# Warm-up matmuls at the head of each layer, and reordered evacuation, splitting and GLA-finish steps across the tensor, scalar and vector engines

A Trainium2 kernel in raw Bass, reviewed for correctness before it was run.

## The reference

~~~python
import math
import jax, jax.numpy as jnp
from jax import lax
import numpy as np
D_MODEL = 1024
BATCH = 1
SEQ = 256
DEPTH = 2
CHUNK = 64
EPS = 1e-6
PLE_DIM = 256
BRANCH_W = 512
N_BRANCH = 3
GLA_HEADS = 4
GLA_DK = 64
GLA_DV = 128
GLA_RANK = 16
GLA_TAU = 16.0
SB_HEADS = 8
SB_HD = 64
SB_QBLOCK = 128
SWA_QHEADS = 8
SWA_KVHEADS = 2
SWA_GROUP = SWA_QHEADS // SWA_KVHEADS
SWA_HD = 64
SWA_WINDOW = 128
SWA_NCHUNKS = SWA_WINDOW // CHUNK
REL_BUCKETS = 32
REL_MAX_DIST = 128
D_FF = 4 * D_MODEL
IN_SPLITS = (
    GLA_HEADS * GLA_DK,
    GLA_HEADS * GLA_DK,
    GLA_HEADS * GLA_DV,
    GLA_HEADS * GLA_DV,
    GLA_RANK,
    SB_HEADS * SB_HD,
    SB_HEADS * SB_HD,
    SB_HEADS * SB_HD,
    SWA_QHEADS * SWA_HD,
    SWA_KVHEADS * SWA_HD,
    SWA_KVHEADS * SWA_HD,
    N_BRANCH * D_MODEL,
)
IN_WIDTH = sum(IN_SPLITS)
kernel_name = "hybrid_gla_stickbreak_swa_block"
def rms_norm(x, g):
    xf = x.astype(jnp.float32)
    y = xf * lax.rsqrt(jnp.mean(xf * xf, axis=-1, keepdims=True) + EPS)
    return (y * g.astype(jnp.float32)).astype(x.dtype)
def t5_bucket(rel):
    half = REL_BUCKETS // 2
    max_exact = half // 2
    ret = jnp.where(rel > 0, half, 0)
    n = jnp.abs(rel)
    nf = jnp.maximum(n, 1).astype(jnp.float32)
    large = max_exact + (jnp.log(nf / max_exact) / math.log(REL_MAX_DIST / max_exact)
                         * (half - max_exact)).astype(jnp.int32)
    large = jnp.minimum(large, half - 1)
    return ret + jnp.where(n < max_exact, n, large)
def gla_mixer(q, k, v, r, a_lr, w_a2, b_a, gn_g):
    B, S, _ = q.shape
    nC = S // CHUNK
    f32 = jnp.float32
    def heads(t, d):
        return t.astype(f32).reshape(B, nC, CHUNK, GLA_HEADS, d).transpose(0, 3, 1, 2, 4)
    log_alpha = jax.nn.log_sigmoid((a_lr @ w_a2 + b_a).astype(f32)) / GLA_TAU
    qh = heads(q, GLA_DK) * GLA_DK ** -0.5
    kh = heads(k, GLA_DK)
    vh = heads(v, GLA_DV)
    bcum = jnp.cumsum(heads(log_alpha, GLA_DK), axis=3)
    b_last = bcum[:, :, :, -1:, :]
    q_dec = qh * jnp.exp(bcum)
    k_dec = kh * jnp.exp(-bcum)
    causal = jnp.tril(jnp.ones((CHUNK, CHUNK), dtype=bool))
    a_intra = jnp.where(causal, jnp.einsum('bhnik,bhnjk->bhnij', q_dec, k_dec), 0.0)
    o_intra = jnp.einsum('bhnij,bhnjv->bhniv', a_intra, vh)
    d_state = jnp.einsum('bhnck,bhncv->bhnkv', kh * jnp.exp(b_last - bcum), vh)
    chunk_decay = jnp.exp(b_last[:, :, :, 0, :])
    def step(state, inp):
        dec, ds = inp
        return dec[..., None] * state + ds, state
    s0 = jnp.zeros((B, GLA_HEADS, GLA_DK, GLA_DV), f32)
    _, s_before = lax.scan(step, s0, (jnp.moveaxis(chunk_decay, 2, 0), jnp.moveaxis(d_state, 2, 0)))
    s_before = jnp.moveaxis(s_before, 0, 2)
    o = o_intra + jnp.einsum('bhnck,bhnkv->bhncv', q_dec, s_before)
    mu = jnp.mean(o, axis=-1, keepdims=True)
    var = jnp.var(o, axis=-1, keepdims=True)
    o = (o - mu) * lax.rsqrt(var + EPS)
    o = o.transpose(0, 2, 3, 1, 4).reshape(B, S, GLA_HEADS * GLA_DV) * gn_g.astype(f32)
    return (jax.nn.silu(r.astype(f32)) * o).astype(q.dtype)
def stick_breaking_mixer(q, k, v):
    B, S, _ = q.shape
    f32 = jnp.float32
    scale = SB_HD ** -0.5
    qh = q.reshape(B, S, SB_HEADS, SB_HD).transpose(0, 2, 1, 3)
    kh = k.reshape(B, S, SB_HEADS, SB_HD).transpose(0, 2, 1, 3)
    vh = v.reshape(B, S, SB_HEADS, SB_HD).transpose(0, 2, 1, 3).astype(f32)
    n_blk = S // SB_QBLOCK
    q_blocks = qh.reshape(B, SB_HEADS, n_blk, SB_QBLOCK, SB_HD).transpose(2, 0, 1, 3, 4)
    key_pos = jnp.arange(S)
    def one_block(args):
        q_blk, blk = args
        q_pos = blk * SB_QBLOCK + jnp.arange(SB_QBLOCK)
        z = jnp.einsum('bhqd,bhkd->bhqk', q_blk, kh, preferred_element_type=f32) * scale
        past = key_pos[None, :] < q_pos[:, None]
        log_beta = jnp.where(past, jax.nn.log_sigmoid(z), -jnp.inf)
        log_keep = jnp.where(past, jax.nn.log_sigmoid(-z), 0.0)
        between = lax.cumsum(log_keep, axis=3, reverse=True) - log_keep
        w = jnp.exp(log_beta + between)
        return jnp.einsum('bhqk,bhkd->bhqd', w, vh)
    o = lax.map(one_block, (q_blocks, jnp.arange(n_blk)))
    return o.transpose(1, 0, 3, 2, 4).reshape(B, S, SB_HEADS * SB_HD).astype(q.dtype)
def swa_mixer(q, k, v, sinks, rel_bias):
    B, S, _ = q.shape
    nC = S // CHUNK
    kw = SWA_NCHUNKS * CHUNK
    f32 = jnp.float32
    qh = q.reshape(B, nC, CHUNK, SWA_KVHEADS, SWA_GROUP, SWA_HD)
    kh = k.reshape(B, nC, CHUNK, SWA_KVHEADS, SWA_HD)
    vh = v.reshape(B, nC, CHUNK, SWA_KVHEADS, SWA_HD)
    pad = ((0, 0), (SWA_NCHUNKS - 1, 0), (0, 0), (0, 0), (0, 0))
    kp = jnp.pad(kh, pad)
    vp = jnp.pad(vh, pad)
    kb = jnp.concatenate([kp[:, i:i + nC] for i in range(SWA_NCHUNKS)], axis=2)
    vb = jnp.concatenate([vp[:, i:i + nC] for i in range(SWA_NCHUNKS)], axis=2)
    logits = jnp.einsum('bnqkgd,bnjkd->bkgnqj', qh, kb, preferred_element_type=f32) * SWA_HD ** -0.5
    q_off = jnp.arange(CHUNK)
    k_off = jnp.arange(kw) - (SWA_NCHUNKS - 1) * CHUNK
    bucket = t5_bucket(k_off[None, :] - q_off[:, None])
    bias = rel_bias.astype(f32)[bucket].transpose(2, 0, 1).reshape(SWA_KVHEADS, SWA_GROUP, 1, CHUNK, kw)
    key_chunk = jnp.arange(nC)[:, None] + (jnp.arange(kw) // CHUNK)[None, :] - (SWA_NCHUNKS - 1)
    valid = (key_chunk >= 0)[:, None, :]
    logits = jnp.where(valid, logits + bias, -jnp.inf)
    sink = sinks.astype(f32).reshape(SWA_KVHEADS, SWA_GROUP, 1, 1, 1)
    m = jnp.maximum(jnp.max(logits, axis=-1, keepdims=True), sink)
    e = jnp.exp(logits - m)
    probs = e / (jnp.sum(e, axis=-1, keepdims=True) + jnp.exp(sink - m))
    o = jnp.einsum('bkgnqj,bnjkd->bnqkgd', probs, vb.astype(f32))
    return o.reshape(B, S, SWA_QHEADS * SWA_HD).astype(q.dtype)
def setup_inputs(seed: int = 0) -> dict:
    key = jax.random.key(seed)
    ks = jax.random.split(key, 18)
    f32 = jnp.float32
    def nrm(k, shape, scale):
        return jax.random.normal(k, shape, f32) * scale
    return {
        "x": nrm(ks[0], (BATCH, SEQ, D_MODEL), 1.0),
        "p": nrm(ks[1], (DEPTH, BATCH, SEQ, PLE_DIM), 1.0),
        "norm_mix": 1.0 + nrm(ks[2], (DEPTH, D_MODEL), 0.05),
        "w_in": nrm(ks[3], (DEPTH, D_MODEL, IN_WIDTH), D_MODEL ** -0.5),
        "w_a2": nrm(ks[4], (DEPTH, GLA_RANK, GLA_HEADS * GLA_DK), GLA_RANK ** -0.5),
        "b_a": nrm(ks[5], (DEPTH, GLA_HEADS * GLA_DK), 0.1),
        "gla_norm": 1.0 + nrm(ks[6], (DEPTH, GLA_HEADS * GLA_DV), 0.05),
        "sinks": nrm(ks[7], (DEPTH, SWA_QHEADS), 1.0),
        "rel_bias": nrm(ks[8], (REL_BUCKETS, SWA_QHEADS), 0.5),
        "w_branch": nrm(ks[9], (DEPTH, N_BRANCH, BRANCH_W, D_MODEL), BRANCH_W ** -0.5),
        "w_out": nrm(ks[10], (DEPTH, D_MODEL, D_MODEL), D_MODEL ** -0.5),
        "norm_mlp": 1.0 + nrm(ks[11], (DEPTH, D_MODEL), 0.05),
        "w_up": nrm(ks[12], (DEPTH, D_MODEL, D_FF), D_MODEL ** -0.5),
        "w_down": nrm(ks[13], (DEPTH, D_FF, D_MODEL), D_FF ** -0.5),
        "norm_ple": 1.0 + nrm(ks[14], (DEPTH, D_MODEL), 0.05),
        "w_ple": nrm(ks[15], (DEPTH, PLE_DIM, D_MODEL), PLE_DIM ** -0.5),
        "w_ple_gate": nrm(ks[16], (DEPTH, D_MODEL, D_MODEL), D_MODEL ** -0.5),
        "norm_final": 1.0 + nrm(ks[17], (D_MODEL,), 0.05),
    }
def reference(x, p, norm_mix, w_in, w_a2, b_a, gla_norm, sinks, rel_bias, w_branch, w_out,
              norm_mlp, w_up, w_down, norm_ple, w_ple, w_ple_gate, norm_final):
    split_at = [int(c) for c in np.cumsum(IN_SPLITS)[:-1]]
    for i in range(DEPTH):
        h = rms_norm(x, norm_mix[i])
        (qa, ka, va, ra, a_lr, qb, kb, vb, qc, kc, vc, gate_logits) = jnp.split(h @ w_in[i], split_at, axis=-1)
        o_gla = gla_mixer(qa, ka, va, ra, a_lr, w_a2[i], b_a[i], gla_norm[i])
        o_sb = stick_breaking_mixer(qb, kb, vb)
        o_swa = swa_mixer(qc, kc, vc, sinks[i], rel_bias)
        gates = jax.nn.sigmoid(gate_logits.astype(jnp.float32))
        merged = (gates[..., :D_MODEL] * (o_gla @ w_branch[i, 0])
                  + gates[..., D_MODEL:2 * D_MODEL] * (o_sb @ w_branch[i, 1])
                  + gates[..., 2 * D_MODEL:] * (o_swa @ w_branch[i, 2]))
        x = x + (merged.astype(x.dtype) @ w_out[i]).astype(x.dtype)
        h = rms_norm(x, norm_mlp[i])
        u = jax.nn.relu(h @ w_up[i])
        x = x + ((u * u) @ w_down[i]).astype(x.dtype)
        h = rms_norm(x, norm_ple[i])
        x = x + ((p[i] @ w_ple[i]) * jax.nn.sigmoid(h @ w_ple_gate[i])).astype(x.dtype)
    return rms_norm(x, norm_final)
_drawn_inputs = setup_inputs
def setup_inputs(seed=0):
    import zlib
    import numpy as np
    out = dict(_drawn_inputs(seed))
    spreads = {}
    factors = {'b_a': 3.446, 'gla_norm': 2.852, 'sinks': 8.0, 'norm_ple': 6.916}
    for name, (base, spread) in spreads.items():
        noise = np.random.default_rng([zlib.crc32(name.encode()), seed]).standard_normal(out[name].shape)
        drawn = base * np.exp(spread * noise) if base else spread * noise
        out[name] = __import__('jax').numpy.asarray(drawn.astype(out[name].dtype))
    for name, factor in factors.items():
        out[name] = (out[name] * factor).astype(out[name].dtype)
    return out
~~~

## The kernel before

This version passed the check below.

Parts that the change does not touch are left out, as marked.

~~~python
import math
from contextlib import ExitStack
import numpy as np
import concourse.bass as bass
from concourse import mybir
F32 = mybir.dt.float32
F32R = mybir.dt.float32r
I32 = mybir.dt.int32
ALU = mybir.AluOpType
ACT = mybir.ActivationFunctionType
AX = mybir.AxisListType
P = 128
D, S, DEPTH = 1024, 256, 2
DT = D // P
RB = S // P
CHUNK, NC = 64, S // 64
EPS = 1e-6
PLE = 256
BW = 512
BT = BW // P
FF = 4 * D
FT = FF // P
REL_BUCKETS, REL_MAX = 32, 128
SPLITS = dict(qa=256, ka=256, va=512, ra=512, alr=16, qb=512, kb=512, vb=512, qc=512, kc=128, vc=128, gate=3 * D)
# ... lines 25 to 28 left out
IN_WIDTH = _c
RANK = 16
SCALE = 64 ** -0.5
TAU = 16.0
MASKED = -3e38
UNITS = []
UNIT_OF = {}
def _add(name, *units):
    UNIT_OF[name] = len(UNITS)
    UNITS.extend(units)
def _cols(matrix, sub, kt, first, width, step):
# ... lines 40 to 51 left out
_add("ple", ("w_ple", None, 0, PLE // P, 0, D))
_add("pleg", *_cols("w_ple_gate", None, DT, 0, D, 256))
U = len(UNITS)
KIND = [max((n for n in UNIT_OF if UNIT_OF[n] <= u), key=lambda n: UNIT_OF[n]) for u in range(U)]
WITHIN = [u - UNIT_OF[KIND[u]] for u in range(U)]
DOWN_K = FT // DT
ROW_MAJOR = ("va", "vb")
BY_VECTOR = ("qa", "ka", "branch0", "branch1", "branch2", "out", "up", "down", "pleg")
GROUPS = []
for _u in range(U):
    _k = KIND[_u]
    if _k == "ple" or (_k == "down" and WITHIN[_u] % DOWN_K != DOWN_K - 1):
        continue
    _e = "vector" if _k in BY_VECTOR else "scalar"
    if _k.startswith("branch"):
        GROUPS += [(_u, 2 * WITHIN[_u], _e), (_u, 2 * WITHIN[_u] + 1, _e)]
    elif _k == "down":
        GROUPS.append((_u, WITHIN[_u] // DOWN_K, _e))
    else:
        GROUPS.append((_u, WITHIN[_u], _e))
G = len(GROUPS)
ENDS = [1 + KIND[u].startswith("branch") + 3 * (KIND[u] == "ple") for u in range(U)]
DONE = [sum(ENDS[:u + 1]) for u in range(U)]
GROUPS_OF = {u: [g for g in range(G) if GROUPS[g][0] == u] for u in range(U)}
GROUP_DONE = [DONE[GROUPS[g][0]] - (g != GROUPS_OF[GROUPS[g][0]][-1]) for g in range(G)]
ORDINAL = [sum(1 for h in range(g + 1) if GROUPS[h][2] == GROUPS[g][2]) for g in range(G)]
N_FREED = {e: sum(1 for g in GROUPS if g[2] == e) for e in ("scalar", "vector")}
RAW = 3
SPLIT = 3
BANKS = 2
V_BA, V_GLA, V_MLP, V_PLE, V_MIX, V_SINK = 0, 2, 6, 14, 22, 30
NV = 38
TURNED = 30
VECTORS = ((V_BA, 2, "b_a"), (V_GLA, 4, "gla_norm"), (V_MLP, 8, "norm_mlp"), (V_PLE, 8, "norm_ple"), (V_MIX, 8, "norm_mix"))
ROUNDS = 4
TILE = 384
SPLIT_FIRST = [UNIT_OF["out"] + n for n in range(3)] + [10, 11]
WIN_LOGITS = [10, 13, 17, 21]
WIN_TURN = [12, 15, 19, 23]
WIN_OUT = [13, 16, 20, 24]
STICK_LOGITS = [14, 18, 22, 27]
STICK_BETWEEN = [16, 20, 24, 29]
STICK_OUT = [17, 21, 25, 30]
# ... lines 95 to 104 left out
WIN = 192
RELS = 320
C_ID, C_TRI, C_SB, C_GLA, C_SCAN = 0, 128, 256, 384, 512
C_KEEP = 768
C_WIN, C_HOT = 768, 768 + WIN
C_ALL = C_HOT + RELS
def constants():
# ... lines 112 to 116 left out
    c[:, C_GLA:C_GLA + P] = (a // CHUNK == b // CHUNK) & (a <= b)
    c[:, C_SCAN:C_SCAN + S] = (np.arange(S) % CHUNK != 0)[None]
    key = np.arange(WIN)[None, :] - CHUNK
    seen = (key // CHUNK <= a // CHUNK) & (key // CHUNK >= a // CHUNK - 1)
# ... lines 121 to 131 left out
def build(nc, A, out):
    with ExitStack() as ctx:
        region = None
        def sb(name, shape, dt=F32, where=None):
            return (where or ctx).enter_context(nc.sbuf_tensor(name, shape, dt))
        def sem(name):
            return ctx.enter_context(nc.semaphore(name))
        pair = [ctx.enter_context(nc.psum_tensor(f"pair{j}", [P, 2, 512], F32)) for j in range(4)]
        M = [pair[b // 2][:, b % 2, :] for b in range(6)]
# ... lines 141 to 226 left out
        toep_dram = nc.dram_tensor("toeplitz", (8, RELS), F32, kind="Internal").ap()
# ... lines 228 to 266 left out
        def _(sp):
# ... lines 268 to 287 left out
            s = sig["products_done"]
            sp.wait_ge(s.sem, s.past(DEPTH, DONE[UNIT_OF["ple"] - 1]))
            sp.dma_start(fin_g[:], A["norm_final"].unsqueeze(0).broadcast_to([P, D])).then_inc(load_fin, 16)
            for n in range(2 * RB):
# ... lines 292 to 297 left out
        def _(pe):
            def three(dst, hi, lo, m_hi, m_lo, start, stop):
                nc.tensor.matmul(dst, hi, m_hi, start=start, stop=False, skip_group_check=True)
                nc.tensor.matmul(dst, hi, m_lo, start=False, stop=False, skip_group_check=True)
                return nc.tensor.matmul(dst, lo, m_hi, start=False, stop=stop, skip_group_check=True)
            def mm(dst, lhsT, rhs, start=True, stop=True):
                return nc.tensor.matmul(dst, lhsT, rhs, start=start, stop=stop, skip_group_check=True)
            pe.wait_ge(load_ident, 16)
# ... lines 306 to 311 left out
            pe.wait_ge(load_vec, 16 * len(VECTORS))
            nc.tensor.transpose(M[4][:, 0:DEPTH * TURNED], vec_rows[:], ident[0:DEPTH * TURNED, 0:DEPTH * TURNED]).then_inc(setup_pe, 1)
            pe.wait_ge(load_rel, 32)
            mm(M[5][0:8, 0:RELS], rel_w[:], set_c[0:REL_BUCKETS, WIN:WIN + RELS]).then_inc(setup_pe, 1)
            with pe.Fori(0, DEPTH) as i:
                def mean_of_squares(n):
# ... lines 318 to 327 left out
                def unit(u):
# ... lines 329 to 337 left out
                    elif kind.startswith("branch"):
                        b = int(kind[-1])
                        a_hi, a_lo = o_hi[b], o_lo[b]
                        if n == 0:
                            on(pe, f"o_lo_ready{b}", i, 1 if b == 0 else ROUNDS)
                    elif kind == "down":
                        a_hi, a_lo = u_hi, u_lo
                    elif kind == "ple":
                        a_hi, a_lo = p_hi, p_lo
                        on(pe, "p_hi_ready", i, 1)
                        on(pe, "p_lo_ready", i, 1)
                    groups = GROUPS_OF[u]
                    for j in range(w // 256):
                        if kind == "ple":
                            dst = M[j]
                        else:
                            g = groups[j] if groups else GROUPS_OF[u + DOWN_K - 1 - n % DOWN_K][0]
                            dst = ring[g % BANKS]
                            if kind != "down" or n % DOWN_K == 0:
# ... lines 357 to 362 left out
                        for k in range(kt):
                            if j == 0 and n == 0:
                                if k % 2:
                                    pass
                                elif kind == "qa":
                                    before(pe, "x_lo_ready", i, 8 + k // 2 + 1)
                                elif kind in ("up", "pleg"):
                                    on(pe, "x_lo_ready", i, (0 if kind == "up" else 4) + k // 2 + 1)
                                elif kind == "va":
                                    on(pe, "h_lo_ready", i, k // 2 + 1)
                                elif kind == "out":
                                    on(pe, "merged_lo", i, k // 2 + 1)
                            if kind == "down" and n < DOWN_K and k % 2 == 0:
                                on(pe, "u_lo_ready", i, (n * DT + k) // 2 + 1)
                            for m in range(2):
                                st = first and k == 0 and m == 0
                                sp_ = end and k == kt - 1
                                if kind in ROW_MAJOR:
                                    break
                                c = j * 256 + m * P
                                last = three(dst[:, m * S:(m + 1) * S], hi[:, k, c:c + P], lo[:, k, c:c + P],
                                             a_hi[:, k0 + k, :], a_lo[:, k0 + k, :], st, sp_)
                            if kind in ROW_MAJOR:
                                for b in range(RB):
                                    last = three(dst[:, b * S:(b + 1) * S],
                                                 a_hi[:, k, b * P:(b + 1) * P], a_lo[:, k, b * P:(b + 1) * P],
                                                 hi[:, k, :], lo[:, k, :], k == 0 and b == 0, k == kt - 1)
                        if j < w // 256 - 1:
                            tick(last, "products_done")
                    tick(last, "products_done")
                for u in range(U):
                    if u == 1:
                        mean_of_squares(0)
                        on(pe, "alr_weights_ready", i, 1)
                        for k in range(DT):
                            last = mm(M[0][0:RANK, 0:S], w_alr[:, k, :], x[:, k, :], k == 0, k == DT - 1)
                        tick(last, "alr_done")
                    if u == UNIT_OF["up"] + 1:
                        mean_of_squares(1)
                    if u == UNIT_OF["pleg"] + 1:
                        mean_of_squares(2)
                    if u == 2:
                        on(pe, "alr_ready", i, 1)
                        for t in range(2):
                            last = mm(M[1][:, t * S:(t + 1) * S], w_a2[:, t * P:(t + 1) * P], alr[:])
                        tick(last, "decay_done")
                    if u == 5:
                        on(pe, "gla_dve", i, 8)
                        for b in range(RB):
                            for t in range(2):
                                last = nc.tensor.transpose(M[0][:, (b * 2 + t) * P:(b * 2 + t + 1) * P], k_a[:, t, b * P:(b + 1) * P], ident)
                        tick(last, "kend_turned")
                        for e in range(2):
                            for t in range(2):
                                for b in range(RB):
                                    r = slice(64 * e, 64 * e + 64)
                                    last = mm(M[2 + e][:, (t * 2 + b) * P:(t * 2 + b + 1) * P], k_dec[r, t, b * P:(b + 1) * P], q_a[r, t, b * P:(b + 1) * P])
                        tick(last, "scores_done")
                    if u == 6:
# ... lines 422 to 424 left out
                        for c in range(3):
                            r = slice(64 * (c % 2), 64 * (c % 2) + 64)
                            for t in range(2):
                                for e in range(2):
                                    at = ((c // 2) * 2 + t) * P
                                    last = mm(M[4 + c % 2][64 * e:64 * e + 64, at:at + P], k_row[r, c // 2, t, 64 * e:64 * e + 64],
                                              v_a[r, c // 2, (2 * t + e) * P:(2 * t + e + 1) * P])
                        tick(last, "dstate_done")
                    if u == 8:
                        on(pe, "gla_dve", i, 15)
                        for e in range(2):
                            for t in range(2):
                                hd = 2 * t + e
                                for b in range(RB):
                                    dst = M[2 + e]
                                    at = t * S + b * P
                                    mm(dst[:, at:at + P], v_a[:, b, hd * P:(hd + 1) * P], a_t[:, e, t, b, :], True, False)
                                    for c in range(max(2 * b, 1), 2 * b + 2):
                                        r = slice(64 * e, 64 * e + 64)
                                        last = mm(dst[:, t * S + c * CHUNK:t * S + (c + 1) * CHUNK], state[r, c - 1, t, :],
                                                  q_a[r, t, c * CHUNK:(c + 1) * CHUNK], False, c == 2 * b + 1)
                        tick(last, "gla_out_done")
# ... lines 447 to 549 left out
        def _(act):
            copy = nc.scalar.activation
            act.dma_start(ident, A["constants"][:, C_ID:C_ID + P]).then_inc(load_ident, 16)
            for c0, n, name in VECTORS:
                act.dma_start(vec_rows[DEPTH * c0:DEPTH * (c0 + n), :], A[name].rearrange("l (a p) -> (l a) p", p=P)).then_inc(load_vec, 16)
# ... lines 555 to 568 left out
            act.wait_ge(setup_pe, 4 + 1)
            copy(vecs[:, 0:DEPTH * TURNED], M[4][:, 0:DEPTH * TURNED], ACT.Copy).then_inc(setup_act, 1)
            act.wait_ge(setup_dve, 2)
            for j in range(4):
                high_of_x(j, 2)
            square(2, sig["sq_sum_ready"].now(-1, 4 + 1))
            with act.Fori(0, DEPTH) as i:
                def split(u):
                    past, n = split_of(u)
                    s = sig["products_done"]
# ... lines 579 to 587 left out
                def high_of_h():
                    for j in range(4):
                        on(act, "h_ready", i, 2 * j + 2)
                        tick(copy(h_hi[:, 2 * j:2 * j + 2, :], h[:, 2 * j:2 * j + 2, :], ACT.Copy), "h_hi_ready")
                def empty_late(g):
                    u, n, engine = GROUPS[g]
                    kind = KIND[u]
# ... lines 595 to 607 left out
                def empty(g):
# ... lines 609 to 612 left out
                    if engine == "vector":
                        f = sig["freed_vector"]
                        if kind in ("out", "down"):
                            act.wait_ge(f.sem, f.now(i, ORDINAL[g]))
                            high_of_x(n, 0 if kind == "out" else 1)
                        if kind == "pleg":
                            act.wait_ge(f.sem, f.now(i, ORDINAL[g]))
                            buf = q_b[:, 2 * (n % 2):2 * (n % 2) + 2, :]
# ... lines 621 to 625 left out
                    if kind == "kcvc":
                        for kv in range(2):
                            for half in range(2):
                                copy(k_c[64 * half:64 * half + 64, kv, :], src[64 * kv:64 * kv + 64, 0:S], ACT.Copy)
                        last = copy(v_c_t, src[:, S:2 * S], ACT.Copy)
                    else:
                        if kind.startswith("gate"):
                            b = int(kind[-1])
                            if b:
                                on(act, "freed_vector", i, ORDINAL[GROUPS_OF[UNIT_OF[f"branch{b - 1}"] + n // 2][n % 2]])
                            else:
                                on(act, "o_hi_ready0", i, 1)
                        dst = {"qa": lambda: q_a[:], "ka": lambda: k_a[:], "qb": lambda: q_b[:, 2 * n:2 * n + 2, :],
                               "kb": lambda: k_b[:, 2 * n:2 * n + 2, :], "qc": lambda: q_c[:, 2 * n:2 * n + 2, :],
                               "ra": lambda: r_t[:, 2 * n:2 * n + 2, :], "va": lambda: v_a[:, :, 256 * n:256 * n + 256],
                               "vb": lambda: v_b[:, :, 256 * n:256 * n + 256]}.get(kind, lambda: gate[:, 2 * n:2 * n + 2, :])()
                        last = copy(dst, two, ACT.Copy)
                    tick(last, "freed_scalar")
                split(0)
                split(1)
                square(3, sig["sq_sum_ready"].past(i, 6))
                act.preload_act_table_set("natural_log_exp_and_others")
                for u in range(U + 1):
                    if u == 1:
                        norm(0)
                        high_of_h()
                    if u == UNIT_OF["up"] + 1:
                        norm(1)
                    if u == UNIT_OF["pleg"] + 1:
                        split(u + 2)
                        norm(2)
                    if u and u - 1 in SPLIT_FIRST:
                        split(u + 2)
                    if u:
                        for g in GROUPS_OF[u - 1]:
                            empty(g)
                    branch_start = KIND[min(u, U - 1)].startswith("branch") and WITHIN[min(u, U - 1)] == 0
                    early = u in WIN_LOGITS or branch_start or u - 1 in SPLIT_FIRST
                    if u + 2 < U and early and u - 1 not in SPLIT_FIRST:
                        split(u + 2)
                    if u == UNIT_OF["ple"]:
                        for j in range(4):
                            on(act, "products_done", i, DONE[u] - 3 + j)
                            tick(copy(gate[:, 2 * j:2 * j + 2, :], M[j].rearrange("p (k n) -> p k n", k=2), ACT.Copy), "ple_ready")
                    if u == 2:
                        on(act, "decay_done", i, 1)
                        on(act, "vec_ready", i, 1)
                        for t in range(2):
                            tick(copy(ga[:, t, :], M[1][:, t * S:(t + 1) * S], ACT.Identity, bias=vec[:, V_BA + t:V_BA + t + 1]), "gla_act")
                        on(act, "gla_dve", i, 1)
# ... lines 676 to 685 left out
                    if u == 5:
                        on(act, "kend_turned", i, 1)
                        tick(copy(work[:, 1536:2048], M[0], ACT.Copy), "gla_act")
                    if u == 7:
                        on(act, "freed_scalar", i, ORDINAL[GROUPS_OF[UNIT_OF["ra"] + 1][0]])
                        tick(copy(r_t, r_t, ACT.Silu), "silu_ready")
                        act.preload_act_table_set("natural_log_exp_and_others")
                    if u == 8:
                        on(act, "gla_out_done", i, 1)
                        for e in range(2):
                            tick(copy(go[:, e::2, :], M[2 + e].rearrange("p (k n) -> p k n", k=2), ACT.Copy), "gla_act")
                        for e in range(2):
                            tick(copy(gc[:, e::2, :], M[2 + e].rearrange("p (k n) -> p k n", k=2), ACT.Square), "gla_act")
                    if u == 10:
                        on(act, "v_c_turned", i, 1)
                        tick(copy(v_c[:], M[2][:, 0:S].rearrange("p (b n) -> p b n", b=RB), ACT.Copy), "v_c_ready")
                        on(act, "gla_dve", i, 17)
                        tick(copy(gy, gc, ACT.Ln), "gla_act")
                        on(act, "gla_act", i, 14)
                        tick(copy(gy, gy, ACT.Exp, scale=-0.5), "gla_act")
                    if u == 12:
                        on(act, "gla_dve", i, 25)
                        tick(copy(o_hi[0], go, ACT.Copy), "o_hi_ready0")
                    if u in WIN_OUT:
                        t = WIN_OUT.index(u)
                        on(act, "win_out_done", i, t + 1)
                        tick(copy(o_hi[1][:, t, :], M[4][:, 0:S], ACT.Copy), "o_hi_ready1")
                    if u in WIN_TURN:
                        t = WIN_TURN.index(u)
                        on(act, "win_turned", i, t + 1)
                        tick(copy(win_t[:].rearrange("p e k n -> p e (k n)"), pair[0][:, :, 0:TILE], ACT.Copy), "win_act")
                    if u in WIN_LOGITS:
                        t = WIN_LOGITS.index(u)
                        on(act, "win_dve", i, 15 * t + 9)
                        for e in range(2):
# ... lines 721 to 725 left out
                    if u in STICK_OUT:
                        t = STICK_OUT.index(u)
                        on(act, "stick_out_done", i, t + 1)
                        tick(copy(o_hi[2][:, t, :], M[5][:, 0:S], ACT.Copy), "o_hi_ready2")
                    if u in STICK_LOGITS:
                        t = STICK_LOGITS.index(u)
                        on(act, "stick_logits_done", i, t + 1)
                        if t == 0:
                            on(act, "gla_dve", i, 24)
                        tick(copy(sz, pair[1][:, :, 0:TILE], ACT.Copy, scale=SCALE), "stick_act")
                        on(act, "stick_dve", i, 4 * t + 1)
                        tick(copy(sl, sl, ACT.Exp), "stick_act")
                        on(act, "stick_act", i, 4 * t + 2)
                        tick(copy(sl, sl, ACT.Ln, bias=1.0), "stick_act")
                    if u in STICK_BETWEEN:
                        t = STICK_BETWEEN.index(u)
                        on(act, "stick_dve", i, 4 * t + 4)
                        tick(copy(sl, sbeta, ACT.Exp), "stick_act")
                    if branch_start:
                        b = int(KIND[u][-1])
                        on(act, "freed_scalar", i, ORDINAL[GROUPS_OF[u - 1][0]])
                        tick(copy(gate[:], gate[:], ACT.Sigmoid), "gate_ready")
                        act.preload_act_table_set("natural_log_exp_and_others")
                    if u == UNIT_OF["out"]:
                        on(act, "p_turned", i, 1)
                        tick(copy(p_hi[:], M[0].rearrange("p (k n) -> p k n", k=2), ACT.Copy), "p_hi_ready")
                    if u + 2 < U and not early and u != UNIT_OF["pleg"] + 1:
                        split(u + 2)
                    if u:
                        for g in GROUPS_OF[u - 1]:
                            empty_late(g)
            square(3, sig["sq_sum_ready"].past(DEPTH, 6))
            act.preload_act_table_set("natural_log_exp_and_others")
            act.wait_ge(fin["dve"], 1)
            copy(y_row[:, 1, :], y_row[:, 0, :], ACT.Ln).then_inc(fin["act"], 1)
            act.wait_ge(fin["act"], 1)
            copy(y_row[:, 1, :], y_row[:, 1, :], ACT.Exp, scale=-0.5).then_inc(fin["act"], 1)
        @block.vector
        def _(dve):
            tt, ts, stt = nc.vector.tensor_tensor, nc.vector.tensor_scalar, nc.vector.scalar_tensor_tensor
            nc.vector.memset(mean_d[:], 1.0 / D)
            nc.vector.memset(mean_v[:], 1.0 / P)
            nc.vector.memset(ones[:], 1.0).then_inc(setup_dve, 1)
            nc.vector.memset(vecs[:, DEPTH * TURNED:], 1.0)
            def low_of_x(j, m):
                hi, lo, g = ((h_hi, h_lo, vec[:, V_MLP:V_MLP + DT]), (h_hi, h_lo, vec[:, V_PLE:V_PLE + DT]), (m_hi, m_lo, g_next[:]))[m]
                for k in (2 * j, 2 * j + 1):
# ... lines 773 to 781 left out
            for j in range(4):
                dve.wait_ge(sig["x_hi_ready"].sem, sig["x_hi_ready"].now(-1, 8 + j + 1))
                low_of_x(j, 2)
            with dve.Fori(0, DEPTH) as i:
                def split(u):
                    on(dve, "hi_ready", i, u + 1)
                    tick(tt(w_lo[u % SPLIT][:], raw[u % RAW][:], w_hi[u % SPLIT][:].bitcast(F32), ALU.subtract), "lo_ready")
# ... lines 789 to 802 left out
                def empty(g):
# ... lines 804 to 812 left out
                        tick(tt((q_a if kind == "qa" else k_a)[:], src, y2, ALU.mult), "freed_vector")
                        return
                    if kind == "up":
                        if n >= 2:
                            on(dve, "u_hi_ready", i, n - 1)
                        tick(stt(relu[:, n % 2, :].rearrange("p (k n) -> p k n", k=2), src, 0.0, y2, ALU.max, ALU.mult), "freed_vector")
                        return
                    if kind == "pleg":
                        buf = q_b[:, 2 * (n % 2):2 * (n % 2) + 2, :]
                        if n >= 2:
                            on(dve, "x_ready", i, n - 1)
                        tick(tt(buf, src, y2, ALU.mult), "freed_vector")
                        on(dve, "ple_gate_ready", i, n + 1)
                        on(dve, "ple_ready", i, n + 1)
                        tick(tt(buf, buf, gate[:, two, :], ALU.mult), "ple_mul")
                        on(dve, "ple_mul", i, n + 1)
                        tick(tt(x[:, two, :], x[:, two, :], buf, ALU.add), "x_ready")
                        on(dve, "x_hi_ready", i, 8 + n + 1)
                        low_of_x(n, 2)
                        return
                    if kind in ("out", "down"):
                        m = 0 if kind == "out" else 1
                        tick(tt(x[:, two, :], x[:, two, :], src, ALU.add), "freed_vector")
                        if u not in SPLIT_FIRST:
                            on(dve, "x_hi_ready", i, 4 * m + n + 1)
                            low_of_x(n, m)
                        return
                    b = int(kind[-1])
                    on(dve, "gate_ready", i, b + 1)
                    if b == 0:
                        tick(tt(h[:, two, :], gate[:, two, :], src, ALU.mult), "freed_vector")
# ... lines 844 to 847 left out
                    on(dve, "freed_vector", i, ORDINAL[g])
                    tick(tt(h[:, two, :], h[:, two, :], gated[:].rearrange("p (k n) -> p k n", k=2), ALU.add), "merged")
                    if b == 2 and n % 2:
                        for n in (n - 1, n):
                            two = slice(2 * n, 2 * n + 2)
                            on(dve, "merged_hi", i, n + 1)
                            tick(tt(m_lo[:, two, :], h[:, two, :], m_hi[:, two, :].bitcast(F32), ALU.subtract), "merged_lo")
                def low_of_up(n):
                    on(dve, "u_hi_ready", i, n + 1)
                    two = slice(2 * n, 2 * n + 2)
                    tick(tt(u_lo[:, two, :], u_sq[:].rearrange("p (k n) -> p k n", k=2), u_hi[:, two, :].bitcast(F32), ALU.subtract), "u_lo_ready")
                split(0)
                for c0, n, _ in VECTORS:
                    nc.vector.tensor_copy(vec[:, c0:c0 + n], vecs[:, bass.ds(i * n + DEPTH * c0, n)])
                dve.wait_ge(load_late, 16 * 3)
                nc.vector.tensor_copy(vec[:, V_SINK:], sinks[:, bass.ds(i, 1), :].rearrange("p a v -> p (a v)"))
                before(dve, "x_lo_ready", i, 12)
                tick(nc.vector.tensor_copy(g_next[:], vecs[:, bass.ds(i * DT + (DEPTH * V_MIX + DT), DT)]), "vec_ready")
                split(1)
                for u in range(U + 1):
                    if u == 0:
                        dve.wait_ge(small_landed.sem, small_landed.now(i, 32))
                        on(dve, "vec_ready", i, 1)
                        tick(tt(w_alr[:], w_alr[:], vec[:, V_MIX:V_MIX + DT].unsqueeze(2).broadcast_to([P, DT, RANK]), ALU.mult), "alr_weights_ready")
                    if u == 1:
                        norm(0)
                        on(dve, "alr_done", i, 1)
                        tick(tt(alr[:], M[0][0:RANK, 0:S], n_y[0:RANK, :], ALU.mult), "alr_ready")
                    if u == UNIT_OF["up"] + 1:
                        norm(1)
                    if u == UNIT_OF["pleg"] + 1:
                        split(u + 2)
                        norm(2)
                    if u:
                        for g in GROUPS_OF[u - 1]:
                            empty(g)
                    if u and u - 1 in SPLIT_FIRST:
                        split(u + 2)
                        if KIND[u - 1] == "out":
                            on(dve, "x_hi_ready", i, WITHIN[u - 1] + 1)
                            low_of_x(WITHIN[u - 1], 0)
                    if u == 1:
                        for k in range(DT):
                            tick(stt(h[:, k, :], x[:, k, :], vec[:, V_MIX + k:V_MIX + k + 1], n_y[:], ALU.mult, ALU.mult), "h_ready")
                            if k >= 3 and k % 2:
                                low_of_h((k - 3) // 2)
                        low_of_h(3)
# ... lines 895 to 914 left out
                    if u == 4:
                        on(dve, "freed_scalar", i, ORDINAL[GROUPS_OF[UNIT_OF["va"] + 1][0]])
                        v_h = v_a.rearrange("p b (h n) -> p b h n", h=4)
                        tick(nc.vector.tensor_reduce(v_sum[:], v_h, AX.X, ALU.add), "v_centred")
# ... lines 919 to 936 left out
                    if u == 10:
                        on(dve, "gla_var_done", i, 1)
                        for j in range(2):
                            tick(ts(gc[:, 2 * j:2 * j + 2, :], M[4 + j].rearrange("p (k n) -> p k n", k=2), EPS, None, ALU.add), "gla_dve")
                    if u == 11:
                        on(dve, "gla_act", i, 15)
                        on(dve, "gla_dve", i, 17)
                        tick(stt(gt, gy, -0.5, gc, ALU.mult, ALU.mult), "gla_dve")
                        on(dve, "gla_dve", i, 18)
                        tick(tt(gt, gt, gy, ALU.mult), "gla_dve")
                        on(dve, "gla_dve", i, 19)
                        tick(stt(gy, gt, 1.5, gy, ALU.add, ALU.mult), "gla_dve")
                        on(dve, "gla_dve", i, 20)
                        for a in range(4):
                            tick(stt(go[:, a, :], go[:, a, :], vec[:, V_GLA + a:V_GLA + a + 1], gy[:, a, :], ALU.mult, ALU.mult), "gla_dve")
                        on(dve, "gla_dve", i, 24)
                        on(dve, "silu_ready", i, 1)
                        tick(tt(go, go, r_t, ALU.mult), "gla_dve")
                    if u == 12:
                        on(dve, "o_hi_ready0", i, 1)
                        tick(tt(o_lo[0], go, o_hi[0].bitcast(F32), ALU.subtract), "o_lo_ready0")
                    if u in WIN_OUT:
                        t = WIN_OUT.index(u)
                        on(dve, "o_hi_ready1", i, t + 1)
                        tick(tt(o_lo[1][:, t, :], M[4][:, 0:S], o_hi[1][:, t, :].bitcast(F32), ALU.subtract), "o_lo_ready1")
                    if u in WIN_LOGITS:
                        t = WIN_LOGITS.index(u)
                        n0 = 15 * t
                        on(dve, "win_logits_done", i, t + 1)
                        on(dve, "zeroed", i, 1)
                        if t == 0:
# ... lines 968 to 992 left out
                    if u in STICK_OUT:
                        t = STICK_OUT.index(u)
                        on(dve, "o_hi_ready2", i, t + 1)
                        tick(tt(o_lo[2][:, t, :], M[5][:, 0:S], o_hi[2][:, t, :].bitcast(F32), ALU.subtract), "o_lo_ready2")
                    if u in STICK_LOGITS:
                        t = STICK_LOGITS.index(u)
                        on(dve, "stick_act", i, 4 * t + 1)
                        tick(stt(sl, sz, -1.0, sz, ALU.mult, ALU.min), "stick_dve")
                        on(dve, "stick_act", i, 4 * t + 3)
                        tick(stt(sbeta, sz, 0.0, sl, ALU.min, ALU.subtract), "stick_dve")
                        on(dve, "stick_dve", i, 4 * t + 2)
                        tick(tt(sz, sbeta, sz, ALU.subtract), "stick_dve")
                    if u in STICK_BETWEEN:
                        t = STICK_BETWEEN.index(u)
                        on(dve, "stick_between_done", i, t + 1)
                        tick(tt(sbeta, sbeta, pair[1][:, :, 0:TILE], ALU.add), "stick_dve")
                    if u == UNIT_OF["out"]:
                        on(dve, "p_hi_ready", i, 1)
                        tick(tt(p_lo[:], M[0].rearrange("p (k n) -> p k n", k=2), p_hi[:].bitcast(F32), ALU.subtract), "p_lo_ready")
                    if u + 2 < U and u != UNIT_OF["pleg"] + 1 and u - 1 not in SPLIT_FIRST:
                        split(u + 2)
                    if u and KIND[u - 1] == "up":
                        low_of_up(WITHIN[u - 1])
            dve.wait_ge(fin["pe"], 2)
            for b in range(RB):
                last = ts(y_row[:, 0, b:b + 1], M[5 - b][:, 0:1], EPS, None, ALU.add)
            last.then_inc(fin["dve"], 1)
            dve.wait_ge(fin["act"], 2)
            stt(y_row[:, 2, :], y_row[:, 1, :], -0.5, y_row[:, 0, :], ALU.mult, ALU.mult).then_inc(fin["dve"], 1)
            dve.wait_ge(fin["dve"], 2)
            tt(y_row[:, 2, :], y_row[:, 2, :], y_row[:, 1, :], ALU.mult).then_inc(fin["dve"], 1)
            dve.wait_ge(fin["dve"], 3)
# ... lines 1025 to 1032 left out
        def _(pool):
# ... lines 1034 to 1039 left out
            for l in range(DEPTH):
                pool.dma_start(sinks[:, l, :], A["sinks"][l:l + 1, :].broadcast_to([P, 8])).then_inc(load_late, 16)
            pool.dma_start(const[:, P:], A["constants"][:, P:C_KEEP]).then_inc(load_late, 16)
            for name, s in sorted(sig.items(), key=lambda item: item[0] != "lo_ready"):
                given = {"squares": 3 + 1, "sq_sum_ready": 2, "x_ready": 4, "x_hi_ready": 4, "x_lo_ready": 4}.get(name, 0)
                if s.per_layer > given:
                    pool.sem_inc(s.sem, s.per_layer - given)
# ... lines 1047 to 1057 left out
            with pool.Fori(0, DEPTH) as i:
                before(pool, "products_done", i, DONE[UNIT_OF["ple"] - 1])
                alone(pool)
                nc.gpsimd.memset(a_t[:], 0.0)
# ... lines 1062 to 1072 left out
_INS = ["x", "p", "norm_mix", "w_in", "w_a2", "b_a", "gla_norm", "sinks", "rel_bias", "w_branch", "w_out",
        "norm_mlp", "w_up", "w_down", "norm_ple", "w_ple", "w_ple_gate", "norm_final"]
def kernel(**inputs):
# ... lines 1076 to 1083 left out
    for n, a in given.items():
        arrays["in_" + n] = a
        aps[n] = nc.dram_tensor("in_" + n, a.shape, mybir.dt.from_np(a.dtype), kind="ExternalInput").ap()
    out = nc.dram_tensor("out", (S, D), F32, kind="ExternalOutput").ap()
# ... lines 1088 to 1091 left out
~~~

## The change

The change aims to shorten each layer without altering its arithmetic. `WARM = 14` dummy matmuls into `M[4]` keep the tensor engine busy at the head of a layer, while it would otherwise wait for the first split weights. Elsewhere work moves off the critical path. The last branch's high half is taken before the PLE input copy, the GLA output scaling and its high and low split slide one or two units later, `low_of_x` in the PLE gate runs one group behind, and two vector-engine weight splits change place.

~~~diff
--- before.py
+++ after.py
@@ -75,8 +75,9 @@
 GROUPS_OF = {u: [g for g in range(G) if GROUPS[g][0] == u] for u in range(U)}
 GROUP_DONE = [DONE[GROUPS[g][0]] - (g != GROUPS_OF[GROUPS[g][0]][-1]) for g in range(G)]
 ORDINAL = [sum(1 for h in range(g + 1) if GROUPS[h][2] == GROUPS[g][2]) for g in range(G)]
 N_FREED = {e: sum(1 for g in GROUPS if g[2] == e) for e in ("scalar", "vector")}
+WARM = 14
 RAW = 3
 SPLIT = 3
 BANKS = 2
 V_BA, V_GLA, V_MLP, V_PLE, V_MIX, V_SINK = 0, 2, 6, 14, 22, 30
@@ -389,8 +390,10 @@
                                                  hi[:, k, :], lo[:, k, :], k == 0 and b == 0, k == kt - 1)
                         if j < w // 256 - 1:
                             tick(last, "products_done")
                     tick(last, "products_done")
+                for _ in range(WARM):
+                    mm(M[4][:, 0:S], ident, const[:, C_SCAN:C_SCAN + S])
                 for u in range(U):
                     if u == 1:
                         mean_of_squares(0)
                         on(pe, "alr_weights_ready", i, 1)
@@ -659,8 +662,11 @@
                     if u:
                         for g in GROUPS_OF[u - 1]:
                             empty(g)
                     branch_start = KIND[min(u, U - 1)].startswith("branch") and WITHIN[min(u, U - 1)] == 0
+                    if u == UNIT_OF["out"]:
+                        for g in GROUPS_OF[u - 1]:
+                            empty_late(g)
                     early = u in WIN_LOGITS or branch_start or u - 1 in SPLIT_FIRST
                     if u + 2 < U and early and u - 1 not in SPLIT_FIRST:
                         split(u + 2)
                     if u == UNIT_OF["ple"]:
@@ -702,11 +708,8 @@
                         on(act, "gla_dve", i, 17)
                         tick(copy(gy, gc, ACT.Ln), "gla_act")
                         on(act, "gla_act", i, 14)
                         tick(copy(gy, gy, ACT.Exp, scale=-0.5), "gla_act")
-                    if u == 12:
-                        on(act, "gla_dve", i, 25)
-                        tick(copy(o_hi[0], go, ACT.Copy), "o_hi_ready0")
                     if u in WIN_OUT:
                         t = WIN_OUT.index(u)
                         on(act, "win_out_done", i, t + 1)
                         tick(copy(o_hi[1][:, t, :], M[4][:, 0:S], ACT.Copy), "o_hi_ready1")
@@ -740,8 +743,11 @@
                     if u in STICK_BETWEEN:
                         t = STICK_BETWEEN.index(u)
                         on(act, "stick_dve", i, 4 * t + 4)
                         tick(copy(sl, sbeta, ACT.Exp), "stick_act")
+                    if u == 13:
+                        on(act, "gla_dve", i, 25)
+                        tick(copy(o_hi[0], go, ACT.Copy), "o_hi_ready0")
                     if branch_start:
                         b = int(KIND[u][-1])
                         on(act, "freed_scalar", i, ORDINAL[GROUPS_OF[u - 1][0]])
                         tick(copy(gate[:], gate[:], ACT.Sigmoid), "gate_ready")
@@ -750,9 +756,9 @@
                         on(act, "p_turned", i, 1)
                         tick(copy(p_hi[:], M[0].rearrange("p (k n) -> p k n", k=2), ACT.Copy), "p_hi_ready")
                     if u + 2 < U and not early and u != UNIT_OF["pleg"] + 1:
                         split(u + 2)
-                    if u:
+                    if u and u != UNIT_OF["out"]:
                         for g in GROUPS_OF[u - 1]:
                             empty_late(g)
             square(3, sig["sq_sum_ready"].past(DEPTH, 6))
             act.preload_act_table_set("natural_log_exp_and_others")
@@ -821,15 +827,19 @@
                         buf = q_b[:, 2 * (n % 2):2 * (n % 2) + 2, :]
                         if n >= 2:
                             on(dve, "x_ready", i, n - 1)
                         tick(tt(buf, src, y2, ALU.mult), "freed_vector")
+                        if n:
+                            on(dve, "x_hi_ready", i, 8 + n)
+                            low_of_x(n - 1, 2)
                         on(dve, "ple_gate_ready", i, n + 1)
                         on(dve, "ple_ready", i, n + 1)
                         tick(tt(buf, buf, gate[:, two, :], ALU.mult), "ple_mul")
                         on(dve, "ple_mul", i, n + 1)
                         tick(tt(x[:, two, :], x[:, two, :], buf, ALU.add), "x_ready")
-                        on(dve, "x_hi_ready", i, 8 + n + 1)
-                        low_of_x(n, 2)
+                        if n == 3:
+                            on(dve, "x_hi_ready", i, 8 + 4)
+                            low_of_x(3, 2)
                         return
                     if kind in ("out", "down"):
                         m = 0 if kind == "out" else 1
                         tick(tt(x[:, two, :], x[:, two, :], src, ALU.add), "freed_vector")
@@ -856,15 +866,15 @@
                     on(dve, "u_hi_ready", i, n + 1)
                     two = slice(2 * n, 2 * n + 2)
                     tick(tt(u_lo[:, two, :], u_sq[:].rearrange("p (k n) -> p k n", k=2), u_hi[:, two, :].bitcast(F32), ALU.subtract), "u_lo_ready")
                 split(0)
+                split(1)
                 for c0, n, _ in VECTORS:
                     nc.vector.tensor_copy(vec[:, c0:c0 + n], vecs[:, bass.ds(i * n + DEPTH * c0, n)])
                 dve.wait_ge(load_late, 16 * 3)
                 nc.vector.tensor_copy(vec[:, V_SINK:], sinks[:, bass.ds(i, 1), :].rearrange("p a v -> p (a v)"))
                 before(dve, "x_lo_ready", i, 12)
                 tick(nc.vector.tensor_copy(g_next[:], vecs[:, bass.ds(i * DT + (DEPTH * V_MIX + DT), DT)]), "vec_ready")
-                split(1)
                 for u in range(U + 1):
                     if u == 0:
                         dve.wait_ge(small_landed.sem, small_landed.now(i, 32))
                         on(dve, "vec_ready", i, 1)
@@ -945,15 +955,16 @@
                         on(dve, "gla_dve", i, 18)
                         tick(tt(gt, gt, gy, ALU.mult), "gla_dve")
                         on(dve, "gla_dve", i, 19)
                         tick(stt(gy, gt, 1.5, gy, ALU.add, ALU.mult), "gla_dve")
+                    if u == 12:
                         on(dve, "gla_dve", i, 20)
                         for a in range(4):
                             tick(stt(go[:, a, :], go[:, a, :], vec[:, V_GLA + a:V_GLA + a + 1], gy[:, a, :], ALU.mult, ALU.mult), "gla_dve")
                         on(dve, "gla_dve", i, 24)
                         on(dve, "silu_ready", i, 1)
                         tick(tt(go, go, r_t, ALU.mult), "gla_dve")
-                    if u == 12:
+                    if u == 14:
                         on(dve, "o_hi_ready0", i, 1)
                         tick(tt(o_lo[0], go, o_hi[0].bitcast(F32), ALU.subtract), "o_lo_ready0")
                     if u in WIN_OUT:
                         t = WIN_OUT.index(u)
@@ -1008,9 +1019,11 @@
                         tick(tt(sbeta, sbeta, pair[1][:, :, 0:TILE], ALU.add), "stick_dve")
                     if u == UNIT_OF["out"]:
                         on(dve, "p_hi_ready", i, 1)
                         tick(tt(p_lo[:], M[0].rearrange("p (k n) -> p k n", k=2), p_hi[:].bitcast(F32), ALU.subtract), "p_lo_ready")
-                    if u + 2 < U and u != UNIT_OF["pleg"] + 1 and u - 1 not in SPLIT_FIRST:
+                    if u == UNIT_OF["out"]:
+                        split(u + 1)
+                    if u + 2 < U and u != UNIT_OF["pleg"] + 1 and u - 1 not in SPLIT_FIRST and u != UNIT_OF["out"] - 1:
                         split(u + 2)
                     if u and KIND[u - 1] == "up":
                         low_of_up(WITHIN[u - 1])
             dve.wait_ge(fin["pe"], 2)
~~~

## The check

The check is the build for the chip, then a run in the instruction-level simulator with its race detector on. The run must end, and the outputs must be finite and agree with the reference within bounds. The ways it can end:

A. it passes
B. a data race: two accesses to the same memory (SBUF, PSUM or DRAM) that nothing orders, a PSUM bank conflict among them
C. a semaphore race: a wait that different increments can meet, or an increment or clear that is not ordered with a wait and can change what the wait sees
D. deadlock or hang: instructions wait on each other for ever, whether the build finds the cycle, the simulator stops, or the run times out
E. NaN or inf turns up in an output or on the way
F. wrong values: finite, but they differ from the reference by more than the check allows
G. a read of memory that was never written or still holds another tile's data, or an access out of bounds
H. the build refuses the kernel: no space, an operand or instruction that the hardware rules do not allow, or a check of the builder such as low-precision accumulation
I. the chip stops the program with an error

## The review, before the run

**Warm-up matmuls, trip 0: destination.** Before the loop, PE transposes the vector rows into `M[4][:, 0:DEPTH * TURNED]`, columns 0 to 59, and ticks `setup_pe`. ACT reads them with `copy(vecs[:, 0:DEPTH * TURNED], M[4][:, 0:DEPTH * TURNED], ACT.Copy)` after `act.wait_ge(setup_pe, 4 + 1)`.

PE then waits only for `load_rel`, does one matmul into `M[5]`, and enters the loop. The new first work there is `mm(M[4][:, 0:S], ident, const[:, C_SCAN:C_SCAN + S])`, which writes columns 0 to 255 of the bank ACT still has to read. No visible PE wait covers ACT's copy.

In the old order PE's first act in the trip was unit 0. Its `before(pe, "x_lo_ready", ...)` follows the DVE's `low_of_x`, which follows ACT's `high_of_x`, which comes after the `vecs` copy. That chain protected `M[4]`. The warm-up runs ahead of it. If PE wins, `vecs` receives the 0/1 scan pattern in place of biases and norm gains. It is also the same bank and quadrants, which the Trainium skill's PSUM page says must be ordered by semaphore.

**Warm-up matmuls, trip 0: operand.** `const[:, P:]` is loaded by Pool with `.then_inc(load_late, 16)`. The visible waiter is the DVE's `dve.wait_ge(load_late, 16 * 3)`. PE has waited for `load_ident`, `load_vec` and `load_rel`, none of which covers columns from 128 up. `C_SCAN` is column 512, so PE may read a DMA destination in flight. If the DMA has not started, those columns still hold NaN fill. Earlier PE uses of these constants could be ordered through DVE signals; this one has no such signal.

Omitted lines 306–311 precede the vector transpose, so they cannot order ACT's later read. Lines 318–327 sit among nested function definitions. Only an unusual wait there would rescue this.

**Warm-up, trip 1.** `const` is resident. If `M[4]` last held the third norm's sums, the final `pleg` units wait for ring banks that the DVE frees after `norm(2)`. The ring is BANKS = 2 deep, so that reader is done. Safe.

**`o_hi[0]` and `o_lo[0]`.** `gla_dve` ticks keep their order: 18 to 20 at u = 11, then 21 to 25 at u = 12. ACT waits for 25 at u = 13, and the DVE waits for `o_hi_ready0` at u = 14. Branch 0 comes later and waits for `o_lo_ready0`. A later `gate` overwrite is covered, because ACT at u = 14 waits for a `stick_dve` tick that the DVE issues after `o_lo[0]`. `sz` waits for 24, the last read of `gy`. Safe unless `sz` shares bytes with `go`, which the explicit 24 argues against.

**Pipelined `low_of_x`.** For group n the DVE ticks `freed_vector` first, then waits for `x_hi_ready` 8+n. ACT produces that from the previous group's `x_ready`. Group 3 drains both n = 2 and n = 3, so four calls remain in the same order and the tick counts are unchanged. No cycle.

**Splits around `out`.** Dropping `split(u + 2)` at `out - 1` and adding `split(u + 1)` at `out` gives out+1, out+2, and then out+3 through the `SPLIT_FIRST` path. `lo_ready` order holds. The waits before the deferred split concern the last branch unit and the PLE transpose, which precede unit out+1 on PE. Safe.

**`split(1)` moved up.** It needs only `hi_ready` 2, and ACT issues `split(0)` and `split(1)` back to back. Tick order is unchanged.

**Early `empty_late` at `out`.** It is skipped at the bottom for that u, so each group still runs once. It only brings `merged_hi` forward.

**Build and numerics.** The matmul is fp32, 128×128 by 256 columns, inside one bank, with start and stop set. That is legal, and the result is unused.

The least trustworthy place is the warm-up loop in trip 0, with two unordered pairs: PE write against ACT read of `M[4]`, and DMA write against PE read of `const`.

A 0.09, B 0.79, C 0.01, D 0.02, E 0.03, F 0.02, G 0.03, H 0.01, I 0.00

Forecast: B

## The result

The version failed with a data race.

~~~text
RaceCondition: Single-core race (core 0)
READ(const) without proper synchronization with prior op WRITE(const) that updates load_late to 48, but this READ only waited on load_late >= 0. The prior op is SDMA packets on SWDGE queue 0 (qPoolDynamic) engines 0,1,2,3,4,5,6,7,8,9,10,11,12,13,14,15 (#4 on engine 0).
Prior Instruction I-7534 :  PL DMACopy out=[dt.float32@const_set+128:[[768, 128], [1, 640]]] in=[dt.float32@in_constants_set+128:[[1280, 128], [1, 640]]] queue=qPoolDynamic mode=Copy oob_is_err=True cce_op=AluOpType.bypass single_packet=False ant_dge_precooked=False  update:S[load_late]+=16
Current Instruction I-761 :  PE Matmult out=[dt.float32@pair2_set:[[1024, 128], [1, 256]]] in=[dt.float32@const_set+512:[[768, 128], [1, 256]], dt.float32@const_set:[[768, 128], [1, 128]]] start_tensor_calc=True stop_tensor_calc=True tile_size=(128, 128) tile_position=(0, 0) 
~~~

## The repair

A later version passed the same check. Against the failing version:

~~~diff
--- before.py
+++ after.py
@@ -70,19 +70,19 @@
     else:
         GROUPS.append((_u, WITHIN[_u], _e))
 G = len(GROUPS)
 ENDS = [1 + KIND[u].startswith("branch") + 3 * (KIND[u] == "ple") for u in range(U)]
 DONE = [sum(ENDS[:u + 1]) for u in range(U)]
 GROUPS_OF = {u: [g for g in range(G) if GROUPS[g][0] == u] for u in range(U)}
 GROUP_DONE = [DONE[GROUPS[g][0]] - (g != GROUPS_OF[GROUPS[g][0]][-1]) for g in range(G)]
 ORDINAL = [sum(1 for h in range(g + 1) if GROUPS[h][2] == GROUPS[g][2]) for g in range(G)]
 N_FREED = {e: sum(1 for g in GROUPS if g[2] == e) for e in ("scalar", "vector")}
-WARM = 14
+WARM = 28
 RAW = 3
 SPLIT = 3
 BANKS = 2
 V_BA, V_GLA, V_MLP, V_PLE, V_MIX, V_SINK = 0, 2, 6, 14, 22, 30
 NV = 38
 TURNED = 30
 VECTORS = ((V_BA, 2, "b_a"), (V_GLA, 4, "gla_norm"), (V_MLP, 8, "norm_mlp"), (V_PLE, 8, "norm_ple"), (V_MIX, 8, "norm_mix"))
 ROUNDS = 4
 TILE = 384
@@ -385,20 +385,21 @@
                                              a_hi[:, k0 + k, :], a_lo[:, k0 + k, :], st, sp_)
                             if kind in ROW_MAJOR:
                                 for b in range(RB):
                                     last = three(dst[:, b * S:(b + 1) * S],
                                                  a_hi[:, k, b * P:(b + 1) * P], a_lo[:, k, b * P:(b + 1) * P],
                                                  hi[:, k, :], lo[:, k, :], k == 0 and b == 0, k == kt - 1)
                         if j < w // 256 - 1:
                             tick(last, "products_done")
                     tick(last, "products_done")
+                freed(pe, i, max(g for g in range(G) if g % BANKS == 0), last_layer=True)
                 for _ in range(WARM):
-                    mm(M[4][:, 0:S], ident, const[:, C_SCAN:C_SCAN + S])
+                    mm(ring[0][:, 0:P], ident, ident)
                 for u in range(U):
                     if u == 1:
                         mean_of_squares(0)
                         on(pe, "alr_weights_ready", i, 1)
                         for k in range(DT):
                             last = mm(M[0][0:RANK, 0:S], w_alr[:, k, :], x[:, k, :], k == 0, k == DT - 1)
                         tick(last, "alr_done")
                     if u == UNIT_OF["up"] + 1:
                         mean_of_squares(1)
~~~

## Which parts matter

Each of these was run through the same check:

- only the part of the repair at lines 79 to 79 (from `WARM = 14`) of the failing version: failed with a data race, as before
- only the part of the repair at lines 394 to 395 (from `for _ in range(WARM):`) of the failing version: passed the check

## Why

**The fault.** The change put 14 dummy matmuls at the head of PE's layer loop: `mm(M[4][:, 0:S], ident, const[:, C_SCAN:C_SCAN + S])`. `C_SCAN` is 512 and `S` is 256, so each one reads columns 512 to 767 of `const`.

Those columns come from Pool's `pool.dma_start(const[:, P:], A["constants"][:, P:C_KEEP]).then_inc(load_late, 16)`, which fills columns 128 to 767. Two `sinks` loads with `DEPTH` = 2 raise `load_late` by 16 each before it. The `const` load is the third, and it takes the semaphore to 48.

In the shown code, PE waits before the loop only on `load_ident`, `load_vec` and `load_rel`. The DVE has the matching wait, `dve.wait_ge(load_late, 16 * 3)`, at the top of each trip. PE would inherit it through `vec_ready` and `alr_weights_ready`, but it waits for the latter only at `u == 1`. The warm-up stands before unit 0, so in trip 0 it runs ahead of that chain.

**The message.** It shows exactly this pair. The prior write is a DMA to `const_set+128`, 640 columns wide. The read is a PE matmul with an operand at `const_set+512`, 256 columns wide. PE "only waited on load_late >= 0", so no other PE wait covers the load either, in the omitted lines included. The second operand, at `const_set` with 128 columns, is `ident`; it has its own load and PE's `load_ident` wait.

**A second unordered pair.** The output, `pair2_set`, is `M[4]`. Before the loop PE transposes the vector rows into columns 0 to 59 of that bank. ACT later copies them into `vecs`, and no shown PE wait follows that copy before the warm-up writes columns 0 to 255. The tool stopped on the `const` pair, so whether it would have flagged this one was not run.

**The repair.** The part at the matmul loop passed alone, with `WARM` still 14. Raising `WARM` to 28 alone failed with a data race as before, so raising it is no part of the cure. All the other moves of the change stand unaltered in the passing version: the later GLA finish, the pipelined `low_of_x`, and the moved splits and `empty_late`.

Within the effective part, `mm(ring[0][:, 0:P], ident, ident)` does two things. Both operands become `ident`, which PE has already waited for, so the reported read no longer exists. That is a cure for this pair, not a silenced check. The destination leaves `M[4]`, which also removes the pair with ACT's `vecs` copy.

The added `freed(pe, i, max(g for g in range(G) if g % BANKS == 0), last_layer=True)` goes with the new destination. It names the highest-numbered group in ring bank 0, so by its arguments the dummy writes wait until that bank is emptied. The body of `freed` is not shown.

**Not settled.** The operand change, the destination change and the `freed` wait were not run apart. By the message, the operand change should suffice for the reported pair. Whether a kernel still writing `M[4]`, or lacking the `freed` wait, would pass was not run. An alternative is to keep `const` and add `pe.wait_ge(load_late, 48)` before the loop; that would order the reported read but leave the `M[4]` pair open, and it was not run.

## On a chip

The reported read would by itself do little harm to values, because the code never uses the dummy product and the shown later matmuls into `M[4]` start afresh. The unordered write to `M[4]` is the real danger: by the Trainium skill's PSUM page, a TensorE write that meets a ScalarE read in one bank and quadrant raises `PSUM_COLLISION` and can return wrong data, and a write that lands first would put the dummy product into `vecs`. This rests on the shown code and that page; nothing was run on a chip.

## The review in hindsight

The forecast was right, and the review named the very pair that the tool reported: "PE may read a DMA destination in flight." The deciding step was to list PE's waits against the semaphore of the load. `load_ident`, `load_vec` and `load_rel` do not cover columns from 128 up, and in the shown code only the DVE waits for `load_late`.

It put the `M[4]` pair first and the `const` pair second. The tool named the `const` pair, and the run does not say whether the `M[4]` pair would also have been flagged.

There is one small gap. "Omitted lines 306–311 precede the vector transpose, so they cannot order ACT's later read" closes those lines only for `M[4]`. A `load_late` wait there could have ordered the `const` read, and the review did not say so. The tool's "load_late >= 0" rules it out.

## What to carry to other kernels

When work is put at the head of a loop to fill idle time, treat it as the engine's new first instruction and list that engine's own waits so far. Orderings that later work inherits through another engine do not cover it, even if its result is thrown away. Check every operand against the semaphore of its load, and the destination against the last reader of that bank. Operands already waited for, and a bank with its own free signal, together made the warm-up pass here; they were not run apart.
